# Two transformer-style blocks with token mixers and gated feed-forward layers

A Trainium2 kernel in Tile, and a series of changes to it. Each change is traced through the code, then its result is given.

The kernel keeps 256 tokens in two SBUF tiles of 128 rows and normalizes them on ScalarE, VectorE and GpSimd. TensorE transposes the normalized rows through `to_T` into `xh` and `xl`, a high and a low float32r part, and `mm3` multiplies such pairs as three matmuls. `unit` streams weights from DRAM into the `raw` slots and splits them into `wh` and `wl`. Every PSUM tile is one bank from an eight-slot pool with tag "b". TensorE runs in program order under `manual_schedule`, while Tile orders the other engines by data dependencies and by slot releases.

## The inputs

The reference program's inputs, by name, type and shape:

~~~text
x: float32 [1, 256, 1024]
meta_tokens: float32 [16, 1024]
norm1: float32 [1, 1024]
w_in: float32 [1, 1024, 2566]
forget_bias: float32 [1, 6]
pool_w: float32 [1, 4, 64, 64]
pool_scale: float32 [1, 256]
fox_out_gain: float32 [1, 384]
sb_out_gain: float32 [1, 384]
w_out: float32 [1, 1024, 1024]
norm2: float32 [1, 1024]
w_gate: float32 [1, 1024, 2816]
w_up: float32 [1, 1024, 2816]
w_down: float32 [1, 2816, 1024]
final_norm: float32 [1024]
norm_ffn1_pre_2: float32 [1, 1024]
norm_ffn1_post_2: float32 [1, 1024]
w_ffn1_in_2: float32 [1, 1024, 5632]
w_ffn1_out_2: float32 [1, 2816, 1024]
norm_mix_pre_2: float32 [1, 1024]
norm_mix_post_2: float32 [1, 1024]
w_mix_in_2: float32 [1, 1024, 3088]
conv_w_2: float32 [1, 3, 512]
conv_b_2: float32 [1, 512]
gate_i_bias_2: float32 [1, 8]
gate_f_bias_2: float32 [1, 8]
mlstm_norm_2: float32 [1, 512]
w_mix_out_2: float32 [1, 1024, 1024]
norm_ffn2_pre_2: float32 [1, 1024]
norm_ffn2_post_2: float32 [1, 1024]
w_ffn2_in_2: float32 [1, 1024, 5632]
w_ffn2_out_2: float32 [1, 2816, 1024]
~~~

## The kernel

This version passes the check below. Parts that the changes do not touch are left out, as marked.

~~~python
from contextlib import ExitStack
import numpy as np
import concourse.bass as bass
import concourse.tile as tile
from concourse import mybir
from concourse._compat import with_exitstack
F32 = mybir.dt.float32
F32R = mybir.dt.float32r
AF = mybir.ActivationFunctionType
ALU = mybir.AluOpType
AX = mybir.AxisListType
PSUM = bass.MemoryType.PSUM
D = 1024
NM = 16
S = 256
T = NM + S
FF = 2816
EPS = 1e-6
NEG = -1e30
LAG = 4
_C = {}
def _consts():
    p = np.arange(128)[:, None]
    cols = []
    def add(name, a):
        full = np.zeros((128, a.shape[1]), np.float32)
        full[: a.shape[0]] = a
        at = sum(c.shape[1] for c in cols)
        _C[name] = (at, a.shape[1])
        cols.append(full)
# ... lines 31 to 55 left out
    add("nsel2", sel)
    j = np.arange(-128, 256)[None, :]
    add("le", (j <= p))
    x = np.arange(128)[None, :]
    z = np.zeros((128, 128))
    add("mge", np.concatenate([z + NEG, np.where(x >= p, 0.0, NEG), z], 1))
    add("mle", np.concatenate([z, np.where(x <= p, 0.0, NEG), z + NEG], 1))
    return np.concatenate(cols, 1).astype(np.float32)
_CONST = _consts()
_RAT = _C["identr"][0]
class Kern:
    def __init__(self, ctx, tc, a, out, dbg=None, stop=None):
        self.ctx, self.tc, self.nc, self.a, self.out, self.dbg = ctx, tc, tc.nc, a, out, dbg or {}
        self.extra, self.turn = None, 0
    def put(self, name, ap):
        if name in self.dbg:
            self.nc.sync.dma_start(self.dbg[name], ap)
    def bank(self, name):
        return self.ps.tile([128, 512], F32, tag="b", name=name)
    def c(self, name, rows=128, lo=0, n=None):
        at, w = _C[name]
        n = w if n is None else n
        if at < _RAT:
            return self.const[:rows, at + lo : at + lo + n]
        at -= _RAT
        return self.constr[:rows, at + lo : at + lo + n]
    def hi(self, out, src, scale=1.0):
        self.nc.scalar.activation(out, src, AF.Copy, scale=scale)
    def lo(self, out, src, hi, scale=None):
        if scale is None:
            self.nc.vector.tensor_tensor(out, src, hi.bitcast(F32), op=ALU.subtract)
        else:
            self.nc.vector.scalar_tensor_tensor(out, src, scale, hi.bitcast(F32), op0=ALU.mult, op1=ALU.subtract)
    def mm3(self, out, l, r, start, stop, skip=False):
        (lh, ll), (rh, rl) = l, r
        mm = self.nc.tensor.matmul
        mm(out, lh, rh, start=start, stop=False, skip_group_check=skip)
        mm(out, lh, rl, start=False, stop=False, skip_group_check=skip)
        mm(out, ll, rh, start=False, stop=stop, skip_group_check=skip)
    def unit(self, srcs, K, C):
        per = min(K, 1024 // C)
        subs = []
        for k0 in range(0, K, per):
            n = per * C
            raw = self.wraw.tile([128, 1024], F32, tag="raw", name="raw")
            rv = raw[:, :n].rearrange("p (k c) -> p k c", k=per)
            for c0, c1, src in srcs:
                self.nc.sync.dma_start(rv[:, :, c0:c1], src[:, k0 : k0 + per, :])
            sub = self.wsub
            if self.extra is not None:
                self.turn = (self.turn + 1) % 16
                sub = self.wsub if self.turn in (0, 3, 6, 8, 11, 13) else self.extra
            h = sub.tile([128, 1024], F32R, tag="wh", name="wh")
            l = sub.tile([128, 1024], F32R, tag="wl", name="wl")
            self.hi(h[:, :n], raw[:, :n])
            self.lo(l[:, :n], raw[:, :n], h[:, :n])
            subs.append((h, l))
        def get(k):
            h, l = subs[k // per]
            o = (k % per) * C
            return h[:, o : o + C], l[:, o : o + C]
        return get
    def narrow(self, pool, src, C):
        raw = pool.tile([128, 8, C], F32, name="nraw")
        self.nc.sync.dma_start(raw, src)
        h = pool.tile([128, 8, C], F32R, name="nh")
        l = pool.tile([128, 8, C], F32R, name="nl")
        self.hi(h, raw)
        self.lo(l, raw, h)
        return lambda k: (h[:, k, :], l[:, k, :])
    def rows(self, w, k0, K, c0, C):
        return w[k0 * 128 : (k0 + K) * 128, c0 : c0 + C].rearrange("(k p) c -> p k c", p=128)
    def gain(self, v):
        t = self.gpool.tile([128, D], F32, tag="gain", name="gain")
        self.nc.gpsimd.dma_start(t, v.to_broadcast([128, D]))
        return t
    def rstd(self, ss, n=1):
        nc = self.nc
        ms = self.small.tile([128, n], F32, tag=f"ms{n}", name="ms")
        nc.vector.tensor_scalar(ms, ss, 1.0 / D, EPS, op0=ALU.mult, op1=ALU.add)
        r = self.small.tile([128, n], F32, tag=f"rs{n}", name="rs")
        nc.gpsimd.tensor_tensor(r, ms, self.mhalf[:, 0:1], op=ALU.pow)
        return r
    def sumsq(self, parts):
        ss = self.small.tile([128, 2], F32, tag="ss", name="ss")
        junk = self.work.tile([128, D], F32, tag="xn", name="junk")
        for i, src in enumerate(parts):
            w = src.shape[1]
            self.nc.scalar.activation(junk[:, w * i : w * i + w], src, AF.Square, accum_out=ss[:, i : i + 1])
        if len(parts) == 2:
            self.nc.vector.tensor_tensor(ss[:, 0:1], ss[:, 0:1], ss[:, 1:2], op=ALU.add)
        return ss[:, 0:1]
    def to_T(self, src, at, n=128):
        nc = self.nc
        per = 8 if n < 64 else 4
        for k0 in range(0, 8, per):
            tp = self.bank("tp").rearrange("p (k n) -> p k n", k=per)[:, :, :n]
            for k in range(per):
                nc.tensor.transpose(tp[:, k, :], src[:n, (k0 + k) * 128 : (k0 + k + 1) * 128], self.c("ident", n, 0, n))
            dst = self.xh[:, k0 : k0 + per, at : at + n]
            self.hi(dst, tp)
            self.lo(self.xl[:, k0 : k0 + per, at : at + n], tp, dst)
    def x(self, k, half):
        o = NM + 128 * half
        return self.xh[:, k, o : o + 128], self.xl[:, k, o : o + 128]
    def setup(self):
        nc, tc, ctx = self.nc, self.tc, self.ctx
        pool = lambda name, bufs, **k: ctx.enter_context(tc.tile_pool(name=name, bufs=bufs, **k))
        self.ps = pool("ps", 8, space=PSUM)
        self.cp = pool("cp", 1)
        self.small = pool("small", 4)
        self.gpool = pool("gp", 2)
        self.wraw = pool("wraw", 4)
        self.wsub = pool("wsub", 6)
        self.res = pool("res", 1)
        self.xh = self.cp.tile([128, 8, T], F32R, name="xh")
        self.xl = self.cp.tile([128, 8, T], F32R, name="xl")
        self.work = pool("work", 2)
        self.const = self.cp.tile([128, _RAT], F32, name="const")
        self.mhalf = self.cp.tile([128, 1], F32, name="mhalf")
        nc.vector.memset(self.mhalf, -0.5)
        self.epst = self.cp.tile([128, 1], F32, name="epst")
        nc.vector.memset(self.epst, EPS)
        self.onet = self.cp.tile([128, 1], F32, name="onet")
        nc.vector.memset(self.onet, 1.0)
        nc.sync.dma_start(self.const[:, :128], self.a["const"][:, :128])
    def constants(self):
        nc, a = self.nc, self.a
        nc.sync.dma_start(self.const[:, 128:], a["const"][:, 128:_RAT])
        c1 = _CONST.shape[1]
        self.constr = self.cp.tile([128, c1 - _RAT], F32R, name="constr")
        for i in range(_RAT, c1, 1024):
            w = min(1024, c1 - i)
            tmp = self.wraw.tile([128, 1024], F32, tag="raw", name="ctmp")
            nc.sync.dma_start(tmp[:, :w], a["const"][:, i : i + w])
            nc.gpsimd.tensor_copy(self.constr[:, i - _RAT : i - _RAT + w], tmp[:, :w])
        vr = self.cp.tile([24, 128], F32, name="vr")
        r128 = lambda v: v.rearrange("o (t p) -> (o t) p", p=128)
        at = 0
        for v in ("pool_scale", "fox_out_gain", "sb_out_gain", "conv_b_2", "conv_w_2"):
            src = r128(a[v]) if v != "conv_w_2" else a[v].rearrange("o j (t p) -> (o j t) p", p=128)
            n = src.shape[0]
            nc.sync.dma_start(vr[at : at + n, :], src)
            setattr(self, "at_" + v, at)
            at += n
        tp = self.bank("tpv")
        nc.tensor.transpose(tp[:, :24], vr, self.c("ident", 24, 0, 24))
        self.vec = self.cp.tile([128, 24], F32, name="vec")
        nc.vector.tensor_copy(self.vec, tp[:, :24])
    def col(self, name, i):
        j = getattr(self, "at_" + name) + i
        return self.vec[:, j : j + 1]
    def logsig(self, pool, z, shape, tag):
        nc = self.nc
        t = pool.tile(shape, F32, tag=tag, name=tag + "t")
        nc.scalar.activation(t, z, AF.Abs)
        nc.scalar.activation(t, t, AF.Exp, scale=-1.0)
        nc.scalar.activation(t, t, AF.Ln, bias=self.onet[: shape[0]])
        r = pool.tile(shape, F32, tag=tag, name=tag + "r")
        nc.vector.scalar_tensor_tensor(r, z, 0.0, t, op0=ALU.min, op1=ALU.subtract)
        return r
    def block1_mix(self, xs):
        nc, tc, a = self.nc, self.tc, self.a
        mix = ExitStack()
        with mix:
            pool = lambda name, bufs=1: mix.enter_context(tc.tile_pool(name=name, bufs=bufs))
            bp = pool("b1")
            bw = pool("b1w", 2)
            mm = lambda *a_, **k_: nc.tensor.matmul(*a_, skip_group_check=True, **k_)
            meta = self.gpool.tile([128, D], F32, tag="gain", name="meta")[:NM]
            g1 = self.gpool.tile([128, D], F32, tag="gain", name="gain")
            for half in range(2):
                nc.sync.dma_start(xs[half], a["x"][128 * half : 128 * half + 128, :])
                if half == 0:
                    nc.scalar.dma_start(g1, a["norm1"].to_broadcast([128, D]))
                    nc.scalar.dma_start(meta, a["meta_tokens"])
            for src, n, o in ((xs[0], 128, NM), (xs[1], 128, NM + 128), (meta, NM, 0)):
                ss = self.small.tile([128, 1], F32, tag="ss1", name="ss")
                xn = self.work.tile([128, D], F32, tag="xn", name="xn1")
                nc.scalar.activation(xn[:n], src, AF.Square, accum_out=ss[:n])
                nc.vector.tensor_scalar(ss[:n], ss[:n], 1.0 / D, EPS, op0=ALU.mult, op1=ALU.add)
                r = self.small.tile([128, 1], F32, tag="rs1", name="rs")
                nc.gpsimd.tensor_tensor(r[:n], ss[:n], self.mhalf[:n], op=ALU.pow)
                nc.vector.scalar_tensor_tensor(xn[:n], src, r[:n], g1[:n], op0=ALU.mult, op1=ALU.mult)
                self.to_T(xn, o, n)
            xh, xl = self.xh, self.xl
            win = a["w_in"]
            def proj(get, c0, m, n0):
                ps = self.bank("pj")
                for k in range(8):
                    wh, wl = get(k)
                    self.mm3(ps[:m, : T - n0], (wh[:, c0 : c0 + m], wl[:, c0 : c0 + m]),
                             (xh[:, k, n0:], xl[:, k, n0:]), k == 0, k == 7)
                return ps[:m, : T - n0]
            def wu(c0, C):
                return self.unit([(0, C, self.rows(win, 0, 8, c0, C))], 8, C)
            def split2(name, ps, m, n, scale=1.0, bufs=1):
                h = bp.tile([m, n], F32R, tag=name + "h", name=name + "h", bufs=bufs)
                l = bp.tile([m, n], F32R, tag=name + "l", name=name + "l", bufs=bufs)
                self.hi(h, ps, scale)
                self.lo(l, ps, h, None if scale == 1.0 else scale)
                return h, l
            yh = bp.tile([128, 8, S], F32R, name="y1h")
            yl = bp.tile([128, 8, S], F32R, name="y1l")
            def qkv(c0):
                for i in range(5):
                    C = 256 if i < 4 else 128
                    get = wu(c0 + 256 * i, C)
                    for j in range(C // 128):
                        t = 2 * i + j
                        ps = proj(get, 128 * j, 128, NM if t < 3 else 0)
                        if t < 3:
                            yield split2("q", ps, 128, S, 0.125, 4)
                        elif t < 6:
                            yield split2("k", ps, 128, T, 1.0, 4)
                        else:
                            v = bp.tile([128, T], F32, tag="vT", name="vT", bufs=4)
                            nc.scalar.copy(v, ps)
                            yield v
            vpad = {}
            for t in range(2):
                for p in range(2):
                    pair = []
                    for x in "hl":
                        v = bp.tile([128, 192], F32R, name=f"vp{x}{t}{p}")
                        nc.gpsimd.memset(v.bitcast(F32), 0.0)
                        pair.append(v)
                    vpad[t, p] = pair
            def zeroed(nm):
                pair = []
                for x in "hl":
                    t = bp.tile([128, 512], F32R, name=nm + x)
                    nc.gpsimd.memset(t[:, 0:128].bitcast(F32), 0.0)
                    pair.append(t)
                return pair
            pt = [zeroed(f"pt{i}") for i in range(2)]
            spt = [zeroed(f"spt{i}") for i in range(2)]
            def vpads(vT, nm, p, joint):
                tiles = []
                tp = self.bank("tpv")
                for t in range(2):
                    nc.tensor.transpose(tp[:, 128 * t : 128 * t + 128], vT[:, NM + 128 * t : NM + 128 * (t + 1)], self.c("ident"))
                w = 96 if joint else 32
                o = 32 * p if joint else 0
                vm = bw.tile([128, w], F32, tag=f"{nm}vm", name="vm")
                nc.gpsimd.memset(vm, 0.0)
                nc.gpsimd.tensor_copy(vm[0:64, o : o + 16], vT[0:64, 0:NM])
                nc.gpsimd.tensor_copy(vm[64:128, o + 16 : o + 32], vT[64:128, 0:NM])
                nc.tensor.transpose(tp[:w, 256:384], vm, self.c("ident"))
                for t in range(2):
                    vh, vl = vpad[t, p % 2]
                    src = tp[:, 128 * t : 128 * t + 128].rearrange("p (i c) -> p i c", i=2)
                    dst = lambda x: x.rearrange("p (i c) -> p i c", c=64)[:, 0::2, :]
                    self.hi(dst(vh), src)
                    self.lo(dst(vl), src, dst(vh))
                    tiles.append((vh, vl))
                return tiles, split2(f"vmT{p}", tp[:w, 256:384], w, 128)
            def av(o, i, vt, pth, ptl, first):
                for t in (1, 0):
                    vh, vl = vt[t]
                    sl = slice(0, 256) if t else slice(256, 512)
                    self.mm3(o, (vh[:, 64 * i : 64 * i + 128], vl[:, 64 * i : 64 * i + 128]),
                             (pth[:, sl], ptl[:, sl]), first and t == 1, False, True)
            def headnorm1(o):
                sq = bw.tile([128, S], F32, tag="sq", name="sq")
                nc.scalar.activation(sq, o, AF.Square)
                return sq
            def headnorm2(o, sq, gain, k):
                ms = self.bank("msp")
                nc.tensor.matmul(ms[:, :S], self.c("blk"), sq, start=True, stop=True)
                r = bw.tile([128, S], F32, tag="hr", name="hr")
                nc.scalar.activation(r, ms[:, :S], AF.Ln, bias=self.epst)
                nc.scalar.activation(r, r, AF.Exp, scale=-0.5)
                y = bw.tile([128, S], F32, tag="sq", name="y")
                nc.vector.scalar_tensor_tensor(y, o, gain, r, op0=ALU.mult, op1=ALU.mult)
                self.hi(yh[:, k, :], y)
                self.lo(yl[:, k, :], y, yh[:, k, :])
            pw = bp.tile([128, 2, 128], F32, name="pw")
            nc.gpsimd.memset(pw, 0.0)
            for g in range(4):
                nc.sync.dma_start(pw[64 * (g % 2) : 64 * (g % 2) + 64, g // 2, 64 * (g % 2) : 64 * (g % 2) + 64], a["pool_w"][g])
            U = {}
            def pool_u(t):
                if t == 0:
                    U["w"] = wu(0, 256)
                ps = proj(U["w"], 128 * t, 128, 0)
                u = bw.tile([128, T], F32, tag="fs", name="u")
                nc.scalar.copy(u, ps)
                d = bw.tile([128, S], F32, tag="sq", name="d")
                cur, w = u, 1
                for step in range(2 + 2 * t):
                    nw = 2 * w
                    part = slice(0, 128) if step < 1 + 2 * t else slice(64, 128)
                    nxt = bw.tile([128, T], F32, tag="spt", name="un")
                    nc.gpsimd.tensor_tensor(nxt[part, nw - 1 :], cur[part, nw - 1 :], cur[part, nw - 1 - w : T - w], op=ALU.add)
                    cur, w = nxt, nw
                    if step >= 2 * t:
                        q = slice(0, 64) if step == 2 * t else slice(64, 128)
                        nc.vector.scalar_tensor_tensor(d[q], cur[q, NM:], 1.0 / w, u[q, NM:], op0=ALU.mult, op1=ALU.subtract)
                U[t] = d
            def pool_w(t):
                ps = self.bank("pl")
                nc.tensor.matmul(ps[:, :S], pw[:, t, :], U[t], start=True, stop=True)
                sc = self.col("pool_scale", t)
                nc.scalar.activation(yh[:, t, :], ps[:, :S], AF.Copy, scale=sc)
                nc.vector.scalar_tensor_tensor(yl[:, t, :], ps[:, :S], sc, yh[:, t, :].bitcast(F32), op0=ALU.mult, op1=ALU.subtract)
            pool_u(0)
            self.constants()
            pool_u(1)
            gl = self.narrow(bp, self.rows(win, 0, 8, 1408, 6), 6)
            fl = proj(gl, 0, 6, 0)
            fb = bp.tile([6, 1], F32, name="fb")
            nc.sync.dma_start(fb, a["forget_bias"].rearrange("o h -> h o"))
            z = bw.tile([6, T], F32, tag="hr", name="flz")
            nc.vector.tensor_scalar(z, fl, fb, None, op0=ALU.add)
            lf = self.logsig(bw, z, [6, T], "P21")
            fox, sb = [], []
            ftiles = qkv(256)
            for _ in range(3):
                fox.append(next(ftiles))
            lts = []
            lt = bp.tile([128, 3, 2, 128], F32R, tag="ltkm", name="lt")
            nc.gpsimd.memset(lt.bitcast(F32), 0.0)
            for i, (t0, n) in enumerate(((0, NM), (NM, 128), (NM + 128, 128))):
                tp = self.bank("tpl")
                nc.tensor.transpose(tp[:n, :6], lf[:, t0 : t0 + n], self.c("ident", 6, 0, 6))
                pair = [lt[:, i, x].rearrange("p (a b) -> p a b", b=32) for x in range(2)]
                src = tp[:n, None, :6].to_broadcast([n, 4, 6])
                self.hi(pair[0][:n, :, 0:6], src)
                self.lo(pair[1][:n, :, 0:6], src, pair[0][:n, :, 0:6])
                lts.append((pair, n, t0))
            for _ in range(2):
                fox.append(next(ftiles))
            cps = self.bank("cps")
            for i, (pair, n, t0) in enumerate(lts):
# ... lines 391 to 393 left out
            C = bp.tile([102, T], F32R, name="C")
            self.hi(C, cps[:102, :T])
            for j in (32, 96):
                self.lo(C[j : j + 6], cps[j : j + 6, :T], C[j : j + 6])
            pool_w(0)
            pool_w(1)
            fox += list(ftiles)
            F = {}
            def f_scores(h):
                p, i = divmod(h, 2)
                if i == 0:
                    F["v", p] = vpads(fox[6 + p], "f", p, False)
                    F["P", p] = [bw.tile([128, 2, 128 * (1 + x)], F32, tag=f"P2{x}", name="P2") for x in range(2)]
                    F["M", p] = [bw.tile([128, 2, 16], F32, tag=f"PM{x}", name="PM") for x in range(2)]
                (qh, ql), (kh, kl) = fox[p], fox[3 + p]
                P2, PM = F["P", p], F["M", p]
                sl = slice(64 * i, 64 * i + 64)
                for half in range(2):
                    w = T if half else 144
                    qs = slice(128 * half, 128 * half + 128)
                    sp = self.bank("fs")
                    self.mm3(sp[:, :T], (qh[sl, qs], ql[sl, qs]), (kh[sl], kl[sl]), True, False)
                    rs = slice(64 * i, 64 * i + 38)
                    nc.tensor.matmul(sp[:, :T], self.c("nsel", 128, h, 1)[rs].to_broadcast([38, 128]), C[rs], start=False, stop=True)
                    s_ = bw.tile([128, T], F32, tag="fs", name="fss")
                    mx = self.small.tile([128, 1], F32, tag="mx", name="mx")
                    nc.vector.tensor_tensor_reduce(s_[:, :w], sp[:, :w], self.c("causal", 128, T - w, w), 1.0, -3e38,
                                                   op0=ALU.add, op1=ALU.max, accum_out=mx)
                    nc.vector.tensor_scalar(mx, mx, -1.0, None, op0=ALU.mult)
                    sm = self.small.tile([128, 1], F32, tag="sm", name="sm")
# ... lines 424 to 427 left out
            def f_transpose(h):
# ... lines 429 to 437 left out
                if i:
# ... lines 439 to 441 left out
                    pmh = bw.tile([32, S], F32R, tag="pmh", name="pmh", bufs=1)
                    pml = bw.tile([32, S], F32R, tag="pml", name="pml", bufs=1)
# ... lines 444 to 446 left out
            def f_av(h):
                p, i = divmod(h, 2)
                vt, vmt = F["v", p]
                if i == 0:
                    F["o", p] = self.bank("oT")[:, :S]
                o = F["o", p]
                av(o, i, vt, *pt[i], i == 0)
                if i:
                    self.mm3(o, vmt, F["m", p], False, True, True)
                    F["s", p] = headnorm1(o)
            def f_norm(p):
                headnorm2(F["o", p], F["s", p], self.col("fox_out_gain", p), 2 + p)
            stiles = qkv(1414)
            T_ = lambda: sb.append(next(stiles))
# ... lines 461 to 491 left out
            km2 = bp.tile([128, 2, 3, 96], F32R, tag="ltkm", name="km")
# ... lines 493 to 501 left out
            G = {}
            def softplus(z, m, n, tag):
                t = bw.tile([m, n], F32, tag=tag, name="spl")
                nc.scalar.activation(t, z, AF.Abs)
                nc.scalar.activation(t, t, AF.Exp, scale=-1.0)
                nc.scalar.activation(t, t, AF.Ln, bias=self.onet[:m])
                nc.vector.scalar_tensor_tensor(t, z, 0.0, t, op0=ALU.max, op1=ALU.add)
                return t
            def s_meta():
                G["zM"] = zM = self.bank("zM")[:96, :S]
                for p in range(3):
                    self.mm3(zM, (kms[0][:, p, :], kms[1][:, p, :]), sb[p], p == 0, p == 2, True)
                s_ = softplus(zM, 96, S, "hr")
                h_ = bp.tile([96, S], F32R, tag="sMh", name="sMh")
                l_ = bp.tile([96, S], F32R, tag="sMl", name="sMl")
                self.hi(h_, s_)
                self.lo(l_, s_, h_)
                G["sM"] = h_, l_
            def s_meta2():
                for x in G["sM"]:
                    mm(G["zM"], self.c("ntri6", 96), x, start=False, stop=False)
# ... lines 523 to 539 left out
            def s_later(h):
# ... lines 541 to 549 left out
                e = bw.tile([128, 384], F32, tag="fs", name="spe")
# ... lines 551 to 554 left out
            def s_av(h):
                p, i = divmod(h, 2)
                if i == 0:
                    G["o", p] = self.bank("sO")[:, :S]
                av(G["o", p], i, G["v", p][0], *pt[i], i == 0)
            def s_metaexp():
                e = bw.tile([96, S], F32, tag="hr", name="eM")
                nc.scalar.activation(e, G["zM"], AF.Exp)
                h_ = bp.tile([96, S], F32R, tag="sMh", name="eMh")
                l_ = bp.tile([96, S], F32R, tag="sMl", name="eMl")
                self.hi(h_, e)
                self.lo(l_, e, h_)
                G["eM"] = h_, l_
            def s_metaav(p):
                self.mm3(G["o", p], G["v", p][1], G["eM"], False, True, True)
                G["s", p] = headnorm1(G["o", p])
            def s_norm(p):
                headnorm2(G["o", p], G["s", p], self.col("sb_out_gain", p), 5 + p)
# ... lines 573 to 602 left out
        def part(half, i):
            if not 0 <= i < 8:
                return
            k = order[i]
            if half == 0:
                got[i] = self.unit([(0, D, self.rows(w, k, 1, 0, D))], 1, D)
            wh, wl = got[i](0)
            hs = slice(128 * half, 128 * half + 128)
            for n in range(2):
                sl = slice(512 * n, 512 * n + 512)
                self.mm3(acc[half][n], (yh[:, k, hs], yl[:, k, hs]), (wh[:, sl], wl[:, sl]), i == 0, i == 7)
# ... lines 614 to 617 left out
    def ffn(self, pre, wg, wu, wd, up0, done):
        nc, tc = self.nc, self.tc
        NCH = FF // 256
        fp = self.fp
        if True:
            gus, dns, ps, gs, gT, acc, rstd = {}, {}, {}, {}, {}, [None, None], [None, None]
            def load_gu(c):
                if c < NCH:
                    gus[c] = self.unit([(0, 256, self.rows(wg, 0, 8, 256 * c, 256)),
                                        (256, 512, self.rows(wu, 0, 8, up0 + 256 * c, 256))], 8, 512)
            def load_dn(c):
                if 0 <= c < NCH:
                    dns[c] = self.unit([(0, D, self.rows(wd, 2 * c, 2, 0, D))], 2, D)
            def gate_up(half, c, part):
# ... lines 632 to 640 left out
                sg = fp.tile([128, 256], F32, tag="sg", name="sg")
                nc.scalar.activation(sg, b[:, 0:256], AF.Silu, scale=rstd[half])
                g = fp.tile([128, 256], F32, tag="g", name="g")
                nc.vector.scalar_tensor_tensor(g, b[:, 256:512], rstd[half], sg, op0=ALU.mult, op1=ALU.mult)
                gs[half] = g
            def transpose(half, c):
                if not 0 <= c < NCH:
                    return
                tp = self.bank("gtp")
                for j in range(2):
                    nc.tensor.transpose(tp[:, 128 * j : 128 * j + 128], gs[half][:, 128 * j : 128 * j + 128], self.c("ident"))
                gh = fp.tile([128, 256], F32R, tag="gh", name="gh")
                gl = fp.tile([128, 256], F32R, tag="gl", name="gl")
                self.hi(gh, tp[:, :256])
                self.lo(gl, tp[:, :256], gh)
                gT[half] = gh, gl
# ... lines 657 to 691 left out
    def gained(self, h, g, half):
        nc = self.nc
        xn = self.work.tile([128, D], F32, tag="xn", name="xn")
        for j in range(2):
            sl = slice(512 * j, 512 * j + 512)
            nc.vector.tensor_tensor(xn[:, sl], h[:, sl], g[:, sl], op=ALU.mult)
        self.to_T(xn, NM + 128 * half)
        return self.rstd(self.sumsq([h]))
    def normed(self, h, g, half):
        nc = self.nc
        r = self.rstd(self.sumsq([h]))
        xn = self.work.tile([128, D], F32, tag="xn", name="xn")
        for j in range(2):
            sl = slice(512 * j, 512 * j + 512)
            nc.vector.scalar_tensor_tensor(xn[:, sl], h[:, sl], r, g[:, sl], op0=ALU.mult, op1=ALU.mult)
        self.to_T(xn, NM + 128 * half)
    def post(self, x, banks, g, scale):
        nc = self.nc
        r = self.rstd(self.sumsq(banks))
        if scale != 1.0:
            nc.vector.tensor_scalar(r, r, scale, None, op0=ALU.mult)
        t = self.work.tile([128, D], F32, tag="xn", name="pt")
        for n in range(2):
            sl = slice(512 * n, 512 * n + 512)
            nc.vector.scalar_tensor_tensor(t[:, sl], banks[n], r, g[:, sl], op0=ALU.mult, op1=ALU.mult)
            nc.vector.tensor_tensor(x[:, sl], x[:, sl], t[:, sl], op=ALU.add)
    def mixer2(self, xs):
        nc, tc, a = self.nc, self.tc, self.a
        mix = ExitStack()
        mm = nc.tensor.matmul
        with mix:
            pool = lambda name, bufs=1: mix.enter_context(tc.tile_pool(name=name, bufs=bufs))
# ... lines 724 to 727 left out
            gb = bp.tile([128, 16], F32, name="gb")
            nc.gpsimd.dma_start(gb[:, 0:8], a["gate_i_bias_2"].to_broadcast([128, 8]))
            nc.gpsimd.dma_start(gb[:, 8:16], a["gate_f_bias_2"].to_broadcast([128, 8]))
            hg = bp.tile([128, 512], F32, name="hg")
            nc.gpsimd.dma_start(hg, a["mlstm_norm_2"].to_broadcast([128, 512]))
            z = bp.tile([128, 2, 16], F32, name="gz")
            sgo = [bp.tile([128, 512], F32, name=f"sgo{h}") for h in range(2)]
            vx = [bp.tile([128, 4, 129], F32, name=f"vx{h}") for h in range(2)]
            def tokmajor(ps, get, C, half, ks=range(8)):
                for k in ks:
                    self.mm3(ps[:, :C], self.x(k, half), get(k), k == 0, k == 7)
            def gates(half):
                ps = self.bank("tg")
                tokmajor(ps, gg, 16, half)
                nc.vector.tensor_tensor(z[:, half, :], ps[:, :16], gb, op=ALU.add)
            def values(half):
                ps = self.bank("tv")
                tokmajor(ps, gv, 512, half)
                nc.gpsimd.memset(vx[half][:, :, 128:129], 1.0)
                nc.scalar.copy(vx[half][:, :, 0:128], ps.rearrange("p (h c) -> p h c", h=4))
            def outgate(half, ps):
                nc.scalar.activation(sgo[half], ps, AF.Sigmoid)
                nc.gpsimd.tensor_tensor(sgo[half], sgo[half], hg, op=ALU.mult)
            gg = self.narrow(bp, self.rows(w, 0, 8, 3072, 16), 16)
            gv = self.unit([(0, 512, self.rows(w, 0, 8, 2048, 512))], 8, 512)
            self.normed(xs[0], gm, 0)
            gates(0)
            values(0)
            self.normed(xs[1], gm, 1)
            go = self.unit([(0, 512, self.rows(w, 0, 8, 2560, 512))], 8, 512)
            po = [self.bank("to") for _ in range(2)]
            tokmajor(po[0], go, 512, 0, range(4))
            gates(1)
            values(1)
            tokmajor(po[0], go, 512, 0, range(4, 8))
            outgate(0, po[0])
            tokmajor(po[1], go, 512, 1)
            outgate(1, po[1])
            def featmajor(get, c0):
                ps = self.bank("fm")
                for k in range(8):
                    wh, wl = get(k)
                    self.mm3(ps[:, :S], (wh[:, c0 : c0 + 128], wl[:, c0 : c0 + 128]),
                             (self.xh[:, k, NM:], self.xl[:, k, NM:]), k == 0, k == 7)
                return ps[:, :S]
            lf = self.logsig(bw, z[:, :, 8:16], [128, 2, 8], "lf")
            lw = [bp.tile([128, 2, 2, 36], F32R, name=f"lw{i}") for i in range(2)]
            liw = bp.tile([128, 2, 36], F32, name="liw")
            nc.gpsimd.memset(liw, 0.0)
            for i in range(2):
                nc.gpsimd.memset(lw[i].bitcast(F32), 0.0)
            for d in range(2):
                cs = slice(32 * d, 32 * d + 4)
                src = lf[:, :, 4 * d : 4 * d + 4]
                self.hi(lw[0][:, :, d, cs], src)
                self.lo(lw[1][:, :, d, cs], src, lw[0][:, :, d, cs])
                nc.vector.tensor_copy(liw[:, :, cs], z[:, :, 4 * d : 4 * d + 4])
            qk = []
            R = bp.tile([128, S], F32, name="R")
            MU = bp.tile([128, S], F32R, name="MU")
            rt = bp.tile([128, 2, 100], F32, name="rt")
            def qk_tiles(u):
                get = self.unit([(0, 256, self.rows(w, 0, 8, 1536 + 256 * u, 256))], 8, 256)
                for j in range(2):
                    ps = featmajor(get, 128 * j)
                    h = bp.tile([128, S], F32R, name=f"qk{u}{j}h")
                    l = bp.tile([128, S], F32R, name=f"qk{u}{j}l")
                    self.hi(h, ps, 1.0 if u else 0.125)
                    self.lo(l, ps, h, None if u else 0.125)
                    qk.append((h, l))
            def gate_rows():
                bps = self.bank("bps")
                n = 0
                for d in range(2):
                    for c in range(2):
                        tri = self.c("ge", 128, 144 - 128 * c, 256) if d == 0 else self.c("le", 128, 128 - 128 * c, 256)
                        for x in range(2):
                            mm(bps[:36, :S], lw[x][:, c, d, :], tri, start=n == 0, stop=n == 7)
# ... lines 806 to 809 left out
                bT = bp.tile([36, S], F32, name="bT")
                nc.scalar.copy(bT, bps[:36, :S])
                nc.gpsimd.memset(R, 0.0)
                nc.vector.tensor_tensor(R[0:36], lps[:36, :S], bT, op=ALU.subtract)
                mus = [bp.tile([36, S], F32, name=f"mu{i}") for i in range(2)]
# ... lines 815 to 831 left out
            def gate_cols():
                tp = self.bank("tpr")
                for c in range(2):
                    nc.tensor.transpose(tp[:, 128 * c : 128 * c + 100], R[0:100, 128 * c : 128 * c + 128], self.c("ident", 100, 0, 100))
                nc.vector.tensor_copy(rt, tp[:, :256].rearrange("p (c x) -> p c x", c=2)[:, :, :100])
            hsum = [bp.tile([128, 4, 128], F32, name=f"hs{i}") for i in range(2)]
            M = {}
            def m_scores(h):
# ... lines 840 to 845 left out
                ss = bw.tile([128, 512], F32, tag="ss", name="ssc")
                nc.scalar.copy(ss, sc)
                for d in range(2):
# ... lines 849 to 854 left out
                    pt_ = bw.tile([128, 512], F32, tag=f"pT{d}", name="pT")
# ... lines 856 to 864 left out
            def m_av(h):
                for c in range(2):
# ... lines 867 to 874 left out
                    dn = self.small.tile([128, 2], F32, tag="dn", name="dn")
# ... lines 876 to 880 left out
                    hf = bw.tile([128, 128], F32, tag="hf", name="hf")
                    nc.scalar.activation(hf, nd[:, 0:128], AF.Copy, scale=dn[:, 0:1])
                    nc.vector.scalar_tensor_tensor(hsum[c][:, h, :], nd[:, 256:384], dn[:, 1:2], hf, op0=ALU.mult, op1=ALU.add)
            yh = bp.tile([128, 8, S], F32R, name="y2h")
            yl = bp.tile([128, 8, S], F32R, name="y2l")
            Y = {}
            def m_norm():
                for c in range(2):
                    s4 = self.small.tile([128, 4], F32, tag="s4", name="s4")
                    for h in range(4):
                        nc.scalar.activation(bw.tile([128, 128], F32, tag="hf", name="junk"), hsum[c][:, h, :], AF.Square, accum_out=s4[:, h : h + 1])
                    nc.vector.tensor_scalar(s4, s4, 1.0 / 128, EPS, op0=ALU.mult, op1=ALU.add)
                    r4 = self.small.tile([128, 4], F32, tag="r4", name="r4")
                    nc.gpsimd.tensor_tensor(r4, s4, self.mhalf.to_broadcast([128, 4]), op=ALU.pow)
                    ym = bw.tile([128, 512], F32, tag="ym", name="ym")
# ... lines 896 to 899 left out
            def m_out():
                for c in range(2):
                    tp = self.bank("ytp").rearrange("p (h n) -> p h n", h=4)
                    for h in range(4):
                        nc.tensor.transpose(tp[:, h, :], Y[c][:, 128 * h : 128 * h + 128], self.c("ident"))
                    dst = slice(128 * c, 128 * c + 128)
                    self.hi(yh[:, 4:8, dst], tp)
                    self.lo(yl[:, 4:8, dst], tp, yh[:, 4:8, dst])
            def conv():
                for u in range(2):
                    cs, ys = [], []
                    for part, c0 in enumerate((512, 1024, 0)):
                        get = self.unit([(0, 256, self.rows(w, 0, 8, c0 + 256 * u, 256))], 8, 256)
                        for j in range(2):
                            t = 2 * u + j
                            ps = featmajor(get, 128 * j)
                            if part == 0:
                                c = bw.tile([128, S], F32, tag=f"cg{j}", name="cg")
                                nc.scalar.copy(c, ps)
                                cs.append(c)
                            elif part == 1:
                                up = bw.tile([128, S + 2], F32, tag="cu", name="cu")
# ... lines 922 to 924 left out
                                y = bw.tile([128, S], F32, tag=f"cy{j}", name="cy")
# ... lines 926 to 966 left out
    def run(self):
# ... lines 968 to 970 left out
        for half in range(2):
            x = self.res.tile([128, D], F32, name=f"x{half}")
# ... lines 973 to 979 left out
        def open_ffn():
            self.fp = ffn.enter_context(tc.tile_pool(name="ffn", bufs=2))
            self.extra = ffn.enter_context(tc.tile_pool(name="wsub2", bufs=9))
        def close_ffn():
            self.extra = None
            ffn.close()
        open_ffn()
        def done(half, banks):
            x = xs[half]
            if not gf:
                gf.append(self.gain(a["final_norm"]))
            for n in range(2):
                sl = slice(512 * n, 512 * n + 512)
                nc.vector.tensor_tensor(x[:, sl], x[:, sl], banks[n], op=ALU.add)
            r = self.rstd(self.sumsq([x]))
            for n in range(2):
                sl = slice(512 * n, 512 * n + 512)
                nc.vector.scalar_tensor_tensor(x[:, sl], x[:, sl], r, gf[0][:, sl], op0=ALU.mult, op1=ALU.mult)
            self.put(f"h2_{half}", x)
# ... lines 999 to 1002 left out
            def done(half, banks):
                if not gp:
                    gp.append(self.gain(a[f"norm_ffn{n}_post_2"]))
                self.post(xs[half], banks, gp[0], 0.5)
                self.put(f"h{2 * n + 1}_{half}", xs[half])
                if n == 2:
                    nc.sync.dma_start(self.out[128 * half : 128 * half + 128, :], xs[half])
# ... lines 1010 to 1016 left out
@with_exitstack
def tile_two_blocks(ctx: ExitStack, tc: tile.TileContext, a, out, dbg=None):
    with tc.manual_schedule(engines={mybir.EngineType.PE}):
        Kern(ctx, tc, a, out, dbg).run()
_INS = [
# ... lines 1022 to 1027 left out
_KEEP = ("conv_w_2", "norm1")
def _aps(nc, inputs):
    arrays, args = {}, {}
    for name in _INS + ["const"]:
        v = _CONST if name == "const" else np.ascontiguousarray(inputs[name])
        arrays[f"in_{name}_dram"] = v
        ap = nc.dram_tensor(f"in_{name}_dram", v.shape, mybir.dt.from_np(v.dtype), kind="ExternalInput").ap()
        if name == "final_norm":
            ap = ap.rearrange("(o n) -> o n", o=1)
        elif len(v.shape) >= 3 and name != "conv_w_2":
            ap = ap[0]
        args[name] = ap
    return arrays, args
def kernel(**inputs):
    import concourse.bacc as _bacc
    from concourse.bass_utils import run_bass_kernel_spmd as _run
    nc = _bacc.Bacc("TRN2", target_bir_lowering=False, num_devices=1)
    arrays, args = _aps(nc, inputs)
    out = nc.dram_tensor("out_0_dram", (1, S, D), F32, kind="ExternalOutput").ap()
    with tile.TileContext(nc) as tc:
        tile_two_blocks(tc, args, out[0])
    r = _run(nc, [arrays], core_ids=[0])
    return r.results[0]["out_0_dram"]
~~~

## The check

Each version is built for the chip and then run in the instruction-level simulator with its race detector on. The run must end, and the outputs must be finite and agree with the reference within bounds. A version can fail by a data race (a PSUM bank conflict among them), a semaphore race, a deadlock, NaN or inf, wrong values, a read of memory that it has not written, or a refusal by the build. The simulator fills memory that was never written with NaN and refuses most reads of bytes that still belong to an earlier tile. Tile gives a tile its slot at its first write; tiles of one tag take their slots in the order in which the code first writes them, while other ready work may be reordered; a deadlock over slots is found when the kernel is built.

## Change 1, to the kernel above

~~~diff
--- before.py
+++ after.py
@@ -174,11 +174,11 @@
         self.const = self.cp.tile([128, _RAT], F32, name="const")
         self.mhalf = self.cp.tile([128, 1], F32, name="mhalf")
         nc.vector.memset(self.mhalf, -0.5)
+        nc.scalar.preload_act_table_set("natural_log_exp_and_others")
         self.epst = self.cp.tile([128, 1], F32, name="epst")
         nc.vector.memset(self.epst, EPS)
         self.onet = self.cp.tile([128, 1], F32, name="onet")
         nc.vector.memset(self.onet, 1.0)
-        nc.sync.dma_start(self.const[:, :128], self.a["const"][:, :128])
     def constants(self):
         nc, a = self.nc, self.a
         nc.sync.dma_start(self.const[:, 128:], a["const"][:, 128:_RAT])
~~~

The change adds a preload of the `natural_log_exp_and_others` activation table set in `setup` and removes the DMA there that loads `self.const[:, :128]`. Two things are to be checked: whether `self.const[:, :128]` is written before the transposes in `to_T` read `ident` from it, and whether each activation after the preload runs with a table set that holds its function.

In the kernel above `self.const` has two writers: the removed line, for columns 0 to 127, and `nc.sync.dma_start(self.const[:, 128:], a["const"][:, 128:_RAT])` in `constants`. The diff leaves the second, and `block1_mix` calls `self.constants()` only after `pool_u(0)`. Ahead of that its opening loop calls `self.to_T(xn, o, n)`, whose transposes take `self.c("ident", n, 0, n)`. That is a slice of `self.const`. No write to `self.const` stands before this read, so Tile has no writer to make it wait for. The first transpose reads bytes that nothing has written; a chip would likewise multiply by whatever SBUF held.

The preload has no data operand. The activations after it include Square, Copy, Abs, Exp, Ln, Silu and Sigmoid. The Trainium skill, under "ScalarE: Activation LUTs", states that a compiler pass puts a table load before each activation that needs one. This place holds, and the run already ends at the unwritten `self.const`.

Verdict: it reads memory that it has not written, or goes out of bounds.

Result: the version read memory that it had not written, or went out of bounds.

~~~text
RuntimeError: Attempt to read data for sbuf tensor const_83 (id: 8) accessed memory that's uninitialized
~~~

## Change 2, to the kernel above

~~~diff
--- before.py
+++ after.py
@@ -757,12 +757,14 @@
             go = self.unit([(0, 512, self.rows(w, 0, 8, 2560, 512))], 8, 512)
             po = [self.bank("to") for _ in range(2)]
             tokmajor(po[0], go, 512, 0, range(4))
-            gates(1)
             values(1)
             tokmajor(po[0], go, 512, 0, range(4, 8))
             outgate(0, po[0])
             tokmajor(po[1], go, 512, 1)
             outgate(1, po[1])
+            tc.keep_in_program_order(nc.scalar.preload_act_table_set("natural_log_exp_and_others"))
+            gates(0)
+            gates(1)
             def featmajor(get, c0):
                 ps = self.bank("fm")
                 for k in range(8):
~~~

The change removes `gates(1)` from before `values(1)` and, after `outgate(1, po[1])`, adds an ordered table preload followed by `gates(0)` and `gates(1)`. Two things are to be checked: whether `gg`, `xh` and `xl` still hold the values the later `gates` calls need and both halves of `z` are final before `logsig` reads them, and whether every `bank` slot comes free in the new order.

`gg` comes from `narrow`, which takes its tiles from `bp`, not from the cycling weight slots. `gates(0)` reads columns 16 to 143 of `xh` and `xl`; `self.normed(xs[1], gm, 1)` writes from column `NM + 128`, which is 144. The early `gates(0)` stays, so the later one rewrites `z[:, 0, :]` with the same sums, and `gates(1)` writes `z[:, 1, :]`. `lf = self.logsig(bw, z[:, :, 8:16], [128, 2, 8], "lf")` is traced after both, so Tile makes it wait for them. Both halves are final.

The pool `ps` has 8 slots. From `po` on, the first writes come in the order `po[0]`, the bank of `values(1)`, `po[1]`, then one bank for each `gates` call: five tiles. The `po` banks are read by Sigmoid, the `values` bank by `nc.scalar.copy`, and the `gates` banks by a Vector add with `gb`. None of these readers needs a later matmul, and the ordered preload is on ScalarE, outside the path of the Vector adds. Every slot comes free.

Verdict: it passes the check.

Result: the version passed the check.

## Change 3, on top of change 2

~~~diff
--- before.py
+++ after.py
@@ -92,7 +92,7 @@
         mm(out, lh, rh, start=start, stop=False, skip_group_check=skip)
         mm(out, lh, rl, start=False, stop=False, skip_group_check=skip)
         mm(out, ll, rh, start=False, stop=stop, skip_group_check=skip)
-    def unit(self, srcs, K, C):
+    def unit(self, srcs, K, C, later=None):
         per = min(K, 1024 // C)
         subs = []
         for k0 in range(0, K, per):
@@ -107,8 +107,11 @@
                 sub = self.wsub if self.turn in (0, 3, 6, 8, 11, 13) else self.extra
             h = sub.tile([128, 1024], F32R, tag="wh", name="wh")
             l = sub.tile([128, 1024], F32R, tag="wl", name="wl")
-            self.hi(h[:, :n], raw[:, :n])
-            self.lo(l[:, :n], raw[:, :n], h[:, :n])
+            split = lambda h=h[:, :n], l=l[:, :n], raw=raw[:, :n]: (self.hi(h, raw), self.lo(l, raw, h))
+            if later is None:
+                split()
+            else:
+                later.append(split)
             subs.append((h, l))
         def get(k):
             h, l = subs[k // per]
@@ -188,7 +191,7 @@
             w = min(1024, c1 - i)
             tmp = self.wraw.tile([128, 1024], F32, tag="raw", name="ctmp")
             nc.sync.dma_start(tmp[:, :w], a["const"][:, i : i + w])
-            nc.gpsimd.tensor_copy(self.constr[:, i - _RAT : i - _RAT + w], tmp[:, :w])
+            nc.vector.tensor_copy(self.constr[:, i - _RAT : i - _RAT + w], tmp[:, :w])
         vr = self.cp.tile([24, 128], F32, name="vr")
         r128 = lambda v: v.rearrange("o (t p) -> (o t) p", p=128)
         at = 0
@@ -224,22 +227,41 @@
             mm = lambda *a_, **k_: nc.tensor.matmul(*a_, skip_group_check=True, **k_)
             meta = self.gpool.tile([128, D], F32, tag="gain", name="meta")[:NM]
             g1 = self.gpool.tile([128, D], F32, tag="gain", name="gain")
-            for half in range(2):
-                nc.sync.dma_start(xs[half], a["x"][128 * half : 128 * half + 128, :])
-                if half == 0:
-                    nc.scalar.dma_start(g1, a["norm1"].to_broadcast([128, D]))
-                    nc.scalar.dma_start(meta, a["meta_tokens"])
-            for src, n, o in ((xs[0], 128, NM), (xs[1], 128, NM + 128), (meta, NM, 0)):
-                ss = self.small.tile([128, 1], F32, tag="ss1", name="ss")
-                xn = self.work.tile([128, D], F32, tag="xn", name="xn1")
-                nc.scalar.activation(xn[:n], src, AF.Square, accum_out=ss[:n])
-                nc.vector.tensor_scalar(ss[:n], ss[:n], 1.0 / D, EPS, op0=ALU.mult, op1=ALU.add)
-                r = self.small.tile([128, 1], F32, tag="rs1", name="rs")
-                nc.gpsimd.tensor_tensor(r[:n], ss[:n], self.mhalf[:n], op=ALU.pow)
-                nc.vector.scalar_tensor_tensor(xn[:n], src, r[:n], g1[:n], op0=ALU.mult, op1=ALU.mult)
-                self.to_T(xn, o, n)
+            nc.sync.dma_start(xs[0], a["x"][0:128, :])
+            nc.scalar.dma_start(meta, a["meta_tokens"])
+            nc.sync.dma_start(g1, a["norm1"].to_broadcast([128, D]))
+            nc.scalar.dma_start(self.const[:, :128], a["const"][:, :128])
+            nc.sync.dma_start(xs[1], a["x"][128:256, :])
+            win = a["w_in"]
+            splits = []
+            wpool = self.unit([(0, 256, self.rows(win, 0, 8, 0, 256))], 8, 256, splits)
+            with tc.manual_schedule(engines={mybir.EngineType.Activation, mybir.EngineType.DVE}):
+                todo = {}
+                def stats(i, src, n):
+                    ss = self.small.tile([128, 1], F32, tag="ss1", name="ss")
+                    xn = self.work.tile([128, D], F32, tag="xn", name="xn1")
+                    nc.scalar.activation(xn[:n], src, AF.Square, accum_out=ss[:n])
+                    nc.vector.tensor_scalar(ss[:n], ss[:n], 1.0 / D, EPS, op0=ALU.mult, op1=ALU.add)
+                    r = self.small.tile([128, 1], F32, tag="rs1", name="rs")
+                    nc.gpsimd.tensor_tensor(r[:n], ss[:n], self.mhalf[:n], op=ALU.pow)
+                    todo[i] = src, n, r, xn
+                def scaled(i):
+                    src, n, r, xn = todo[i]
+                    for j in range(2):
+                        sl = slice(512 * j, 512 * j + 512)
+                        nc.vector.scalar_tensor_tensor(xn[:n, sl], src[:, sl], r[:n], g1[:n, sl], op0=ALU.mult, op1=ALU.mult)
+                stats(0, xs[0], 128)
+                stats(2, meta, NM)
+                scaled(0)
+                scaled(2)
+                self.to_T(todo[0][3], NM)
+                self.to_T(todo[2][3], 0, NM)
+                stats(1, xs[1], 128)
+                scaled(1)
+                splits[0]()
+                self.to_T(todo[1][3], NM + 128)
+                splits[1]()
             xh, xl = self.xh, self.xl
-            win = a["w_in"]
             def proj(get, c0, m, n0):
                 ps = self.bank("pj")
                 for k in range(8):
@@ -332,13 +354,12 @@
                 self.lo(yl[:, k, :], y, yh[:, k, :])
             pw = bp.tile([128, 2, 128], F32, name="pw")
             nc.gpsimd.memset(pw, 0.0)
-            for g in range(4):
+            def pool_weights():
+              for g in range(4):
                 nc.sync.dma_start(pw[64 * (g % 2) : 64 * (g % 2) + 64, g // 2, 64 * (g % 2) : 64 * (g % 2) + 64], a["pool_w"][g])
             U = {}
             def pool_u(t):
-                if t == 0:
-                    U["w"] = wu(0, 256)
-                ps = proj(U["w"], 128 * t, 128, 0)
+                ps = proj(wpool, 128 * t, 128, 0)
                 u = bw.tile([128, T], F32, tag="fs", name="u")
                 nc.scalar.copy(u, ps)
                 d = bw.tile([128, S], F32, tag="sq", name="d")
@@ -360,7 +381,6 @@
                 nc.scalar.activation(yh[:, t, :], ps[:, :S], AF.Copy, scale=sc)
                 nc.vector.scalar_tensor_tensor(yl[:, t, :], ps[:, :S], sc, yh[:, t, :].bitcast(F32), op0=ALU.mult, op1=ALU.subtract)
             pool_u(0)
-            self.constants()
             pool_u(1)
             gl = self.narrow(bp, self.rows(win, 0, 8, 1408, 6), 6)
             fl = proj(gl, 0, 6, 0)
@@ -371,7 +391,10 @@
             lf = self.logsig(bw, z, [6, T], "P21")
             fox, sb = [], []
             ftiles = qkv(256)
-            for _ in range(3):
+            fox.append(next(ftiles))
+            self.constants()
+            pool_weights()
+            for _ in range(2):
                 fox.append(next(ftiles))
             lts = []
             lt = bp.tile([128, 3, 2, 128], F32R, tag="ltkm", name="lt")
@@ -751,7 +774,6 @@
             gg = self.narrow(bp, self.rows(w, 0, 8, 3072, 16), 16)
             gv = self.unit([(0, 512, self.rows(w, 0, 8, 2048, 512))], 8, 512)
             self.normed(xs[0], gm, 0)
-            gates(0)
             values(0)
             self.normed(xs[1], gm, 1)
             go = self.unit([(0, 512, self.rows(w, 0, 8, 2560, 512))], 8, 512)
~~~

The change fixes the Activation and DVE order in the opening norms, defers weight splits, moves constant and pool-weight loads, copies `constr` on the Vector engine, and drops the early `gates(0)`. Two things are to be checked: whether the third `xn` tile can take its slot under the fixed order without a circular wait, and whether every reader of `constr`, `vec` and `pw` follows `constants` and `pool_weights`.

`work` has two buffers, and tag "xn" is first written by the Square in `stats`. `stats(0, xs[0], 128)` and `stats(2, meta, NM)` take both slots. `stats(1, xs[1], 128)` follows `self.to_T(todo[0][3], NM)` in the code. On the fixed Activation order its Square stands behind the `hi` copies of both earlier `to_T` calls. It waits for TensorE's transposes of the first `xn`, which need `scaled(0)` on DVE. That also stands earlier and reads `xs[0]`, `g1` and the GpSimd `r`, which need no later step. The five `to_T` banks fit in eight slots, so no wait points forward.

`wpool` has two subs, and `splits[0]()` and `splits[1]()` both run before `proj(wpool, 128 * t, 128, 0)`. `pool_u`, the forget projection with `logsig`, and the first `next(ftiles)` read weights, `xh`, `xl`, `fb`, `onet` and tiles that they write themselves, none of which `constants` or `pool_weights` fills. `self.constants()` and `pool_weights()` come next. `pool_w(0)`, the first printed reader of `pw` and `vec`, is later, and `self.constr` does not exist earlier. In `mixer2` the late `gates(0)` and `gates(1)` write both halves of `z` before `logsig`.

Verdict: it passes the check.

Result: the version passed the check.

## Change 4, on top of change 3

~~~diff
--- before.py
+++ after.py
@@ -177,11 +177,11 @@
         self.const = self.cp.tile([128, _RAT], F32, name="const")
         self.mhalf = self.cp.tile([128, 1], F32, name="mhalf")
         nc.vector.memset(self.mhalf, -0.5)
+        nc.scalar.preload_act_table_set("natural_log_exp_and_others")
         self.epst = self.cp.tile([128, 1], F32, name="epst")
         nc.vector.memset(self.epst, EPS)
         self.onet = self.cp.tile([128, 1], F32, name="onet")
         nc.vector.memset(self.onet, 1.0)
-        nc.sync.dma_start(self.const[:, :128], self.a["const"][:, :128])
     def constants(self):
         nc, a = self.nc, self.a
         nc.sync.dma_start(self.const[:, 128:], a["const"][:, 128:_RAT])
~~~

The change adds an activation table preload in `setup` and removes the load of `self.const[:, :128]` there, leaving the load in `block1_mix`. Two things are to be checked: whether the `block1_mix` load covers all of `self.const[:, :128]` ahead of every read of `ident`, and whether each activation after the preload runs with a table set that holds its function.

`block1_mix` holds `nc.scalar.dma_start(self.const[:, :128], a["const"][:, :128])`. It names the same 128 columns of the tile and the same 128 columns of the source as the removed line, so what it covers is unchanged. It is traced before `wpool` is loaded and before the `manual_schedule` section. The first printed readers of `ident` are the transposes in `self.to_T(todo[0][3], NM)`, inside that section. Tile records the DMA as writer and makes TensorE wait for its completion. `constants` writes `self.const` only from column 128 on. Every read of `ident` therefore finds written bytes.

The preload stands in `setup` with no tile operand, so it adds no dependency. `block1_mix` then uses Square and Copy, and `logsig` uses Abs, Exp and Ln; Silu and Sigmoid come in `ffn` and `outgate`. The Trainium skill, under "ScalarE: Activation LUTs", states that a compiler pass puts a load before every activation that needs one, and that this named set holds both exp and ln. Whatever set the preload leaves active, each function still has its table.

Verdict: it passes the check.

Result: the version passed the check.

## Change 5, on top of change 3

~~~diff
--- before.py
+++ after.py
@@ -177,11 +177,11 @@
         self.const = self.cp.tile([128, _RAT], F32, name="const")
         self.mhalf = self.cp.tile([128, 1], F32, name="mhalf")
         nc.vector.memset(self.mhalf, -0.5)
+        nc.scalar.preload_act_table_set("natural_log_exp_and_others")
         self.epst = self.cp.tile([128, 1], F32, name="epst")
         nc.vector.memset(self.epst, EPS)
         self.onet = self.cp.tile([128, 1], F32, name="onet")
         nc.vector.memset(self.onet, 1.0)
-        nc.sync.dma_start(self.const[:, :128], self.a["const"][:, :128])
     def constants(self):
         nc, a = self.nc, self.a
         nc.sync.dma_start(self.const[:, 128:], a["const"][:, 128:_RAT])
@@ -191,7 +191,7 @@
             w = min(1024, c1 - i)
             tmp = self.wraw.tile([128, 1024], F32, tag="raw", name="ctmp")
             nc.sync.dma_start(tmp[:, :w], a["const"][:, i : i + w])
-            nc.vector.tensor_copy(self.constr[:, i - _RAT : i - _RAT + w], tmp[:, :w])
+            nc.gpsimd.tensor_copy(self.constr[:, i - _RAT : i - _RAT + w], tmp[:, :w])
         vr = self.cp.tile([24, 128], F32, name="vr")
         r128 = lambda v: v.rearrange("o (t p) -> (o t) p", p=128)
         at = 0
~~~

The change preloads an activation table set in `setup`, removes the `self.const[:, :128]` load there, and moves the `constr` copies from the Vector engine to GpSimd. Two things are to be checked: whether `self.const[:, :128]` is written before `to_T` reads `ident`, and whether the GpSimd copies finish before matmuls read `constr` and before the `raw` slots are reused.

One writer of `self.const[:, :128]` remains: `nc.scalar.dma_start(self.const[:, :128], a["const"][:, :128])` in `block1_mix`, with the same columns as the removed line. It is traced before the `manual_schedule` section whose `to_T` calls transpose with `ident`. Tile makes those transposes wait for the DMA, so `ident` is written.

In `constants` each chunk of up to 1024 columns is loaded into a `ctmp` tile of tag "raw" and copied once by `nc.gpsimd.tensor_copy`. A matmul that reads `constr` depends on that copy, and a slot passes on only after all accessors of its tile, so the next load into that slot waits for the copy. Source and destination are both SBUF on equal partitions; the Trainium skill, under "GPSIMD Engine Reference", gives each core its own 16 partitions, so no core reads another's. The four `raw` slots hold two tiles of `wpool` and two of the first `qkv` unit before `ctmp`. Their splits wait for nothing that `constants` writes, and a copy's one input is its own load, so there is no circle.

Verdict: it passes the check.

Result: the version passed the check.

## Change 6, on top of change 3

~~~diff
--- before.py
+++ after.py
@@ -177,11 +177,11 @@
         self.const = self.cp.tile([128, _RAT], F32, name="const")
         self.mhalf = self.cp.tile([128, 1], F32, name="mhalf")
         nc.vector.memset(self.mhalf, -0.5)
+        nc.scalar.preload_act_table_set("natural_log_exp_and_others")
         self.epst = self.cp.tile([128, 1], F32, name="epst")
         nc.vector.memset(self.epst, EPS)
         self.onet = self.cp.tile([128, 1], F32, name="onet")
         nc.vector.memset(self.onet, 1.0)
-        nc.sync.dma_start(self.const[:, :128], self.a["const"][:, :128])
     def constants(self):
         nc, a = self.nc, self.a
         nc.sync.dma_start(self.const[:, 128:], a["const"][:, 128:_RAT])
@@ -779,14 +779,12 @@
             go = self.unit([(0, 512, self.rows(w, 0, 8, 2560, 512))], 8, 512)
             po = [self.bank("to") for _ in range(2)]
             tokmajor(po[0], go, 512, 0, range(4))
+            gates(1)
             values(1)
             tokmajor(po[0], go, 512, 0, range(4, 8))
             outgate(0, po[0])
             tokmajor(po[1], go, 512, 1)
             outgate(1, po[1])
-            tc.keep_in_program_order(nc.scalar.preload_act_table_set("natural_log_exp_and_others"))
-            gates(0)
-            gates(1)
             def featmajor(get, c0):
                 ps = self.bank("fm")
                 for k in range(8):
~~~

The change preloads a table set in `setup`, removes the `self.const[:, :128]` load there, and in `mixer2` replaces the late preload, `gates(0)` and `gates(1)` with `gates(1)` before `values(1)`. Two things are to be checked: whether `self.const[:, :128]` is written before `to_T` reads `ident`, and whether both halves of `z` are written before `logsig` and the `liw` copies read them.

`nc.scalar.dma_start(self.const[:, :128], a["const"][:, :128])` remains in `block1_mix`, ahead of the first `to_T`, and covers the columns of the removed load. Tile makes the transposes wait for it, so `ident` is written.

`z` is `bp.tile([128, 2, 16], F32, name="gz")`, 32 floats per partition, and its printed writer is the Vector add in `gates` into `z[:, half, :]`. The version it starts from has two `gates` calls, both after `outgate(1, po[1])`. The diff deletes both and puts back only `gates(1)`, before `values(1)`. That writes floats 16 to 31; floats 0 to 15, which are 64 bytes per partition, receive nothing.

`lf = self.logsig(bw, z[:, :, 8:16], [128, 2, 8], "lf")` reads floats 8 to 15 as well as 24 to 31, and the copies into `liw` read 0 to 7. `z` takes its slot at the write of `gates(1)`, so half 0 still holds what lay in that memory before. The read of `z` is refused; on a chip the gates of the first 128 tokens would be garbage.

Verdict: it reads memory that it has not written, or goes out of bounds.

Result: the version read memory that it had not written, or went out of bounds.

~~~text
RuntimeError: Attempt to read data for sbuf tensor gz_5056 (id: 909) accessed memory that's potentially conflicting with
  - g_4897 (line 666, id: 880)
~~~

## Change 7, on top of change 3

~~~diff
--- before.py
+++ after.py
@@ -177,11 +177,11 @@
         self.const = self.cp.tile([128, _RAT], F32, name="const")
         self.mhalf = self.cp.tile([128, 1], F32, name="mhalf")
         nc.vector.memset(self.mhalf, -0.5)
+        nc.scalar.preload_act_table_set("natural_log_exp_and_others")
         self.epst = self.cp.tile([128, 1], F32, name="epst")
         nc.vector.memset(self.epst, EPS)
         self.onet = self.cp.tile([128, 1], F32, name="onet")
         nc.vector.memset(self.onet, 1.0)
-        nc.sync.dma_start(self.const[:, :128], self.a["const"][:, :128])
     def constants(self):
         nc, a = self.nc, self.a
         nc.sync.dma_start(self.const[:, 128:], a["const"][:, 128:_RAT])
@@ -359,7 +359,9 @@
                 nc.sync.dma_start(pw[64 * (g % 2) : 64 * (g % 2) + 64, g // 2, 64 * (g % 2) : 64 * (g % 2) + 64], a["pool_w"][g])
             U = {}
             def pool_u(t):
-                ps = proj(wpool, 128 * t, 128, 0)
+                if t == 0:
+                    U["w"] = wu(0, 256)
+                ps = proj(U["w"], 128 * t, 128, 0)
                 u = bw.tile([128, T], F32, tag="fs", name="u")
                 nc.scalar.copy(u, ps)
                 d = bw.tile([128, S], F32, tag="sq", name="d")
~~~

The change preloads a table set in `setup`, removes the `self.const[:, :128]` load there, and makes `pool_u` load its weights through `wu(0, 256)` instead of using `wpool`. Two things are to be checked: whether `self.const[:, :128]` is written before `to_T` reads `ident`, and whether the `raw`, `wh` and `wl` slots taken for `wpool` are released so that later units can proceed.

The remaining writer of `self.const[:, :128]` is `nc.scalar.dma_start(self.const[:, :128], a["const"][:, :128])` in `block1_mix`, over the same 128 columns as the removed load. It is traced before the `to_T` calls, and Tile makes their transposes wait for it. `ident` is written when read.

`wpool` is still built: K = 8 and C = 256 give `per` = 4, so it takes two `raw`, two `wh` and two `wl` tiles. `splits[0]()` and `splits[1]()` still run `hi` and `lo` on each. The accessors of a `raw` tile are its DMA, `hi` and `lo`; of `wh`, `hi` and `lo`; of `wl`, only `lo`. A slot's release waits for the tile's accessors, all traced before `pool_u`, so a missing matmul holds nothing back.

`wu(0, 256)` takes two further subs over the same rows and columns 0 to 255 of `win`, so the weights are the same values. `U["w"]` is set at `t == 0` and kept for `t == 1`, apart from the keys 0 and 1. `proj` waits for the new splits.

Verdict: it passes the check.

Result: the version passed the check.
